# A change to a kernel

A Trainium2 kernel in raw Bass. Each change is traced through the code before it is run; then its result is given, and at the end why.

## The inputs

From the reference program:

~~~python
D_MODEL = 1024
BATCH = 1
SEQ = 1024
DEPTH = 1
D_MIX = D_MODEL
D_A = D_MIX // 2
D_B = D_MIX - D_A
HEAD_DIM = 64
N_GROUPS_A = D_A // HEAD_DIM
N_GROUPS_B = D_B // HEAD_DIM
K_SHORT = 3
K_CONFORMER = 31
K_FFN = 3
D_FF = 2816
D_IN = 3 * D_A + 2 * D_B
RMS_EPS = 1e-6
LN_EPS = 1e-5
DEPTH_2 = 2
N_A = DEPTH_2 // 2
N_B = DEPTH_2 - N_A
EXPAND = 2
A_WIDTH = EXPAND * D_MODEL
POOL_WINDOWS = (2, 4, 8, 16)
N_POOL_GROUPS = len(POOL_WINDOWS)
GROUP_WIDTH = A_WIDTH // N_POOL_GROUPS
N_HEADS = D_MODEL // HEAD_DIM
N_KV_HEADS = max(1, N_HEADS // 8)
GQA_GROUPS = N_HEADS // N_KV_HEADS
B_WIDTH = N_HEADS * HEAD_DIM
WINDOW = 128
BLOCK = 128
N_BUCKETS = 32
MAX_DISTANCE = 128
EPS = 1e-6
NEG_INF = -1e30
_drawn_inputs = setup_inputs
def setup_inputs(seed=0):
    out = dict(first_inputs(seed))
    for name, value in second_inputs(seed + 1).items():
        if name != "x":
            out[name + "_2"] = value
    return out
def setup_inputs(seed=0):
    import zlib
    import numpy as np
    out = dict(_drawn_inputs(seed))
    spreads = {}
    factors = {'conv_b_b': 4.085,
     'ln_b_b': 7.492,
     'norm_g_2': 4.152,
     'ada_b_2': 3.799,
     'a_scale_2': 3.038,
     'kv_norm_g_2': 8.0,
     'kv_ada_b_2': 8.0,
     'b_sinks_2': 64.0,
     'rel_bias_2': 3.25}
    for name, (base, spread) in spreads.items():
        noise = np.random.default_rng([zlib.crc32(name.encode()), seed]).standard_normal(out[name].shape)
        drawn = base * np.exp(spread * noise) if base else spread * noise
        out[name] = __import__('jax').numpy.asarray(drawn.astype(out[name].dtype))
    for name, factor in factors.items():
        out[name] = (out[name] * factor).astype(out[name].dtype)
    return out
~~~

## The kernel

This version passes the check below. Parts that the changes do not touch are left out, as marked.

~~~python
import math
from contextlib import ExitStack
import concourse.bass as bass
from concourse import mybir
P = 128
D = 1024
S = 1024
HALF = S // 2
KT = D // P
DM = 512
MT = DM // P
DFF = 2816
# ... lines 13 to 16 left out
HEADS, HD = 16, 64
BLOCK = 128
NB = S // BLOCK
BUCKETS, MAX_DISTANCE = 32, 128
NEG = -1e30
RLEN = 384
VEC = {}
# ... lines 24 to 33 left out
WINDOW = 192
# ... lines 35 to 45 left out
FFN_SLAB, ROW_SLAB, POOL_SLAB, GROUP_SLAB, ATT_SLAB = 28, 32, 54, 58, 82
POOL_FIRST = POOL_SLAB + 2 * SEVENS
SKIPPED = POOL_FIRST + 14 * GROUPS - ATT_SLAB
# ... lines 49 to 65 left out
POOL_PAIRS = [("z", 2, 0), ("u", 3, 0), ("z", 2, 1), ("u", 3, 1), ("z", 1, 0), ("u", 2, 0), ("z", 1, 1), ("u", 2, 1),
# ... lines 67 to 73 left out
    for n, (kind, g, which) in enumerate(POOL_PAIRS):
# ... lines 75 to 77 left out
    at, plan = 0, {}
# ... lines 79 to 137 left out
    last = SEVEN_TILE + 7 * (SEVENS - 1)
# ... lines 139 to 141 left out
    last = POOL_SEVEN_TILE + 7 * 13
    return (last + 2, last + 4, last + 5, last + 7, last + 7, last + 7)[s] if s < 6 else refill_after(GROUP_SLAB + s)
def refill_after(g, per=0, times=1):
    need = []
    for i in range(times):
        at = g + (per[0] * i if per else 0)
# ... lines 148 to 155 left out
def build(nc, x_in, vec_in, slab_in, ada_in, c_in, rel_in, sink_in, row_scratch, skew_scratch, out):
# ... lines 157 to 159 left out
    with root:
        def sb(scope, name, shape, dt=f32):
            return scope.enter_context(nc.sbuf_tensor(name, shape, dt))
        def sem(name):
            return root.enter_context(nc.semaphore(name))
# ... lines 165 to 171 left out
        zero = sb(root, "zero", [P, 1])
        scrap = sb(root, "scrap", [P, 1])
        sinks = sb(root, "sinks", [P, HEADS])
        neg_top = sb(root, "neg_top", [P, 4, 4])
        total = sb(root, "total", [P, 4, 4])
        ident = sb(root, "ident", [P, P])
# ... lines 178 to 196 left out
        HH = sb(root, "norm_hi", [P, KT, S], f32r)
        HL = sb(root, "norm_lo", [P, KT, S], f32r)
        WH = [sb(root, f"w_hi{n}", [P, 1024], f32r) for n in range(6)]
        WL = [sb(root, f"w_lo{n}", [P, 1024], f32r) for n in range(6)]
        RAW = [sb(root, f"w_raw{n}", [P, 1024]) for n in range(2)]
        with ExitStack() as s:
# ... lines 203 to 206 left out
            by_distance = sb(s, "by_distance", [HEADS, RLEN])
        with ExitStack() as s:
            sb(s, "below_rstd", [P, 7, S])
            RS = sb(s, "mix_rstd", [P, S])
        with ExitStack() as s:
            EXH_RAW = sb(s, "y_back", [P, 6, S])
            EX_RAW = sb(s, "sum_raw", [P, 6, S])
        with ExitStack() as s:
            EXH = sb(s, "sum_hi", [P, 6, S], f32r)
            EXL = sb(s, "sum_lo", [P, 6, S], f32r)
            FIRST_Y = [sb(s, f"first_y_{n}", [P, S], f32r) for n in ("hi", "lo")]
        with ExitStack() as s:
# ... lines 219 to 221 left out
        with ExitStack() as s:
            sb(s, "below_pair_b", [P, 12, S])
            PAIR_B = sb(s, "pair_b", [P, 2, S])
        with ExitStack() as s:
            sb(s, "below_temps", [P, 14, S])
            T = [sb(s, f"temp{n}", [P, 1044]) for n in range(3)]
        with ExitStack() as s:
            Q = sb(s, "q_then_o", [P, KT, S])
# ... lines 230 to 236 stand in the diff
            AZ = sb(s, "att_gate", [P, 2, S])
        C_ACT = T[2][:, 16:16 + D]
# ... lines 239 to 241 left out
        V = [w[:, :].rearrange("p (b c) -> p b c", b=NB) for w in (WH[0], WL[0])]
        PT = [w[:, :].rearrange("p (k h q) -> p k (h q)", k=2, h=4) for w in (WH[1], WL[1])]
        VT = ZR[0]
        QP = Q[:, :, :].rearrange("p (n b) c -> p n (b c)", b=2)
        psum = root.enter_context(nc.psum_tensor("psum", [P, 8, 512], f32))
        bank = [psum[:, n, :] for n in range(8)]
# ... lines 248 to 250 left out
        x_scratch = nc.dram_tensor("stream_scratch", (P, KT, S), f32, kind="Internal").ap()
        p_scratch = nc.dram_tensor("pooled_scratch", (4 * GROUPS, P, S), f32, kind="Internal").ap()
        z_scratch = nc.dram_tensor("pool_gate_scratch", (4 * GROUPS, P, S), f32, kind="Internal").ap()
        y_scratch = nc.dram_tensor("ffn_y_scratch", (FT, P, S), f32, kind="Internal").ap()
# ... lines 255 to 260 left out
        bias_ready = [sem(f"bias_ready{n}") for n in range(4)]
# ... lines 262 to 264 left out
        tiles = sem("tiles")
# ... lines 266 to 303 left out
        set_kept = [sem(f"set_kept{n}") for n in range(3)]
        p_in = [sem(f"p_in{n}") for n in range(2)]
# ... lines 306 to 311 stand in the diff
        sink_negated, sink_set, az_ready = sem("sink_negated"), sem("sink_set"), sem("az_ready")
        mixed_copied = sem("mixed_copied")
        az_done, ay_hi, ay_lo, out_done = sem("az_done"), sem("ay_hi"), sem("ay_lo"), sem("out_done")
        def hs(half):
            return slice(HALF * half, HALF * half + HALF)
        def body(t, half=None):
            return t[:, 16:16 + S] if half is None else t[:, 16 + HALF * half:16 + HALF * half + HALF]
# ... lines 319 to 328 left out
        def quarter(q):
            return slice(HALF + HALF // 2 * q, HALF + HALF // 2 * (q + 1))
# ... lines 331 to 333 left out
            return body(T[2])[:, quarter(q)]
        def quarter_sums(q, e):
# ... lines 336 to 345 stand in the diff
        POOL_LOWS += [(KV, m) for m in (9, 12, 15)] + [(ATT, m) for m in (1, 4, 7, 10, 13)]
        def pool_lows(n, m):
            return sum(APPLIED_BEFORE[o] + i <= APPLIED_BEFORE[n] + m for o, i in POOL_LOWS)
        def dve_lows(n, m):
            return APPLIED_BEFORE[n] + m + 1 - pool_lows(n, m)
        def piece(n, m):
            if n == FFN:
                return X[:, m % 8, hs(m // 8)]
# ... lines 354 to 360 stand in the diff
            return bank[4 + n].rearrange("p (b c) -> p b c", b=4)[:, :, HD * group:HD * group + HD]
        def mixed_part(side, part):
            cols = slice(2 * BLOCK * side, 2 * BLOCK * side + 2 * BLOCK)
            return bank[2][HD * part:HD * part + HD, cols].rearrange("p (a b) -> p a b", a=2)
        def mixed_place(w, side):
            group, sub = divmod(w, 16)
            return QP[HD * side:HD * side + HD, 2 * group:2 * group + 2, BLOCK * sub:BLOCK * sub + BLOCK]
        def query_tile(tile, half=None):
            pair = QP[:, tile // 2, :].rearrange("p (s b q) -> p s b q", b=2, q=HD)
            return pair[:, :, tile % 2, :] if half is None else pair[:, 8 * half:8 * half + 8, tile % 2, :]
        def by_window(row):
# ... lines 372 to 385 stand in the diff
            return 2 * STATS_BEFORE[n] + half + 1
        def gain(n, k):
# ... lines 388 to 461 left out
        block = root.enter_context(nc.Block())
        @block.sync
        def _(sp):
# ... lines 465 to 555 left out
            def keep_pool_pair(n):
                kind, g, which = POOL_PAIRS[n]
# ... lines 558 to 622 left out
            for n in range(2):
                if n:
                    sp.wait_ge(keys_ready, 16)
                keys = slab_in[ATT_SLAB + SKIPPED + n, :, :].rearrange("p (k c) -> p k c", k=KT)[:, :, HD * n:HD * n + HD]
# ... lines 627 to 640 left out
        def _(gp):
# ... lines 642 to 659 left out
            def piece_low(n, m):
# ... lines 661 to 663 left out
                if shift(n, k) is not None:
                    nc.gpsimd.tensor_tensor(src, src, shift(n, k).to_broadcast([P, HALF]), ALU.add).then_inc(pool_shifted, 1)
# ... lines 666 to 682 left out
            nc.gpsimd.memset(ident[:, :], 1.0).then_inc(ident_zero, 1)
# ... lines 684 to 719 left out
            for j in range(MT):
# ... lines 721 to 738 left out
                for half in range(2):
# ... lines 740 to 743 left out
                    nc.gpsimd.tensor_tensor(y, y, body(T[1], half), ALU.mult).then_inc(my_done, 1)
# ... lines 745 to 760 left out
            def weight_sums(n):
                raw = seven_raw(n)
                a11, a12, a21, a22 = raw[0][:, hs(0)], raw[0][:, hs(1)], raw[1][:, hs(0)], raw[1][:, hs(1)]
                s2 = S2_RAW
# ... lines 765 to 772 left out
                nc.gpsimd.tensor_tensor(s2, a22, a11, ALU.subtract).then_inc(sums_made, 1)
                gp.wait_ge(sums_made, 4 * n + 3)
                nc.gpsimd.tensor_tensor(a12, a12, s2, ALU.subtract).then_inc(sums_made, 1)
# ... lines 776 to 813 left out
            piece_low(ATT, 13)
            lows(ATT_SLAB + 6, ATT_SLAB + 8)
# ... lines 816 to 840 stand in the diff
                    straight(g, g + 1)
            straight(ATT_SLAB + 15, ATT_SLAB + 16)
            gp.wait_ge(mixed, 32)
# ... lines 844 to 852 left out
        @block.tensor
        def _(pe):
            def products(dst, terms):
                for n, (wh, wl, xh, xl) in enumerate(terms):
# ... lines 857 to 883 left out
            def freed(j, own, own_base, before):
                if j >= 4:
                    pe.wait_ge(own, own_base + j - 3)
# ... lines 887 to 1102 left out
            def group_down(i, j, slab, gated, last=False):
# ... lines 1104 to 1106 left out
                for m in range(16):
# ... lines 1108 to 1116 left out
                    products(bank[m % 4], [(WH[place][:, cols], WL[place][:, cols],
                                            GYH[:, r, hs(half)], GYL[:, r, hs(half)])
                                           for r, place in enumerate(places)]).then_inc(tiles, 1)
# ... lines 1120 to 1135 left out
            for b in range(NB):
                last = nc.tensor.transpose(bank[4 + b // 4][:, P * (b % 4):P * (b % 4) + P],
                                           VT[:, P * b:P * b + P], ident[:, :])
# ... lines 1139 to 1141 left out
            pe.wait_ge(v_split, 4)
            def second_gate(j):
                pe.wait_ge(slab_ready, ATT_SLAB + 12 + j // 2 + 1)
                pe.wait_ge(top_done, 4 * (31 + j // 2))
                slab_tile(Z_TILE + 4 + j, SLAB_PLACE[ATT_SLAB + 12] + j // 2, j % 2, at=bank[4 + j])
            def gate_step(n):
                tile, k = divmod(n, KT)
                e, half = divmod(tile, 2)
# ... lines 1150 to 1152 left out
                cols = slice(P * k, P * k + P)
# ... lines 1154 to 1158 left out
                if k == KT - 1:
                    last.then_inc(tiles, 1)
            def scores(u):
# ... lines 1162 to 1199 stand in the diff
                    scores(u)
                else:
                    second_gate(u - 32)
# ... lines 1203 to 1207 left out
                if u >= 4:
                    mix_values(u - 4)
                if 3 <= u < 35:
# ... lines 1211 to 1217 stand in the diff
                    pe.wait_ge(o_read, 32)
            t, g, a, d, done = Z_TILE + 8, ATT_SLAB + 14, Z_ACTS + 8, 400, 0
# ... lines 1220 to 1233 left out
            def quarter_spread(q, dst):
                pe.wait_ge(rstd_done, 2 * STATS_BEFORE[FIN2] + 2 + q)
                for b in range(2):
                    last = nc.tensor.transpose(dst[:, P * b:P * b + P],
                                               stat_col[:, 1, 2 * q + b:2 * q + b + 1].to_broadcast([P, P]), ident[:, :])
# ... lines 1239 to 1271 left out
        def _(act):
            loads = [0]
            def weight_hi(g, at, place, refill):
# ... lines 1275 to 1277 left out
                nc.scalar.copy(WH[place][:, :], RAW[at % 2][:, :]).then_inc(w_hi_done, 1)
# ... lines 1279 to 1298 left out
            def mean_root(n, half):
                act.wait_ge(stat_done, 2 * STATS_BEFORE[n] + half + 1)
                bias = eps[:, 2:3] if n == POOL else eps[:, 0:1]
                nc.scalar.activation(stat_col[:, half, :], stat_bank(n, half)[:, 0:4], ACT.Sqrt, bias=bias, scale=1.0 / D).then_inc(root_done, 1)
            def hi(n, m):
                half, k = divmod(m, 8)
                act.wait_ge(norm_done, APPLIED_BEFORE[n] + m + 1)
                if shift(n, k) is None:
                    nc.scalar.copy(HH[:, k, hs(half)], piece(n, m)).then_inc(hi_done, 1)
# ... lines 1308 to 1333 left out
            def read_tile(t, dst, func=ACT.Copy, scale=1.0):
                count, b = t if isinstance(t, tuple) else (t, t % 4)
                act.wait_ge(tiles, count + 1)
                nc.scalar.activation(dst, bank[b], func, scale=scale).then_inc(act_read, 1)
# ... lines 1338 to 1340 left out
            def plain(m):
# ... lines 1342 to 1344 left out
                nc.scalar.activation(HH[:, k, hs(half)], X[:, k, hs(half)], ACT.Identity, bias=zero[:, :],
                                     scale=v("mix_g", k)).then_inc(plain_hi, 1)
# ... lines 1347 to 1351 left out
            for m in range(16):
                plain(m)
                if m == 7:
                    act.wait_ge(raw_ready[1], 16)
                    for part in range(2):
                        nc.scalar.copy(WH[1][:, hs(part)], RAW[1][:, hs(part)]).then_inc(
# ... lines 1358 to 1373 left out
            for half in range(2):
                act.wait_ge(first_scaled, half + 1)
                gate_sigmoid(half)
                nc.scalar.copy(RS[:, hs(half)], bank[4 + half]).then_inc(rstd_kept, 1)
# ... lines 1378 to 1390 left out
            act.dma_start(skew_scratch, row_scratch.unsqueeze(1).to_broadcast([HEADS, P, RLEN])).then_inc(skew_out, 16)
            act.wait_ge(glu_done, 2 * MT)
            def tap(j, n):
                nc.scalar.activation(body(T[min(n, 1)]), T[2][:, 15 + n:15 + n + S], ACT.Identity, bias=zero[:, :],
                                     scale=v("conv_a", 3 * j + n)).then_inc(tap_made, 1)
# ... lines 1396 to 1401 left out
            for j in range(MT):
# ... lines 1403 to 1428 left out
                for half in range(2):
                    act.wait_ge(my_done, 2 * j + half + 1)
                    nc.scalar.copy(MYH[j // 2][:, j % 2, hs(half)], body(T[0], half)).then_inc(my_hi, 1)
            ln_squares(1, 0, 4)
            for half in range(2):
                act.wait_ge(ln_var, half + 1)
                nc.scalar.activation(stat_col[:, half, :], bank[4 + half][:, 0:4], ACT.Sqrt, bias=eps[:, 1:2],
                                     scale=1.0 / DM).then_inc(ln_root, 1)
            for m, (half, j) in enumerate(LN_ORDER):
# ... lines 1438 to 1443 left out
                nc.scalar.activation(c, c, ACT.Silu, bias=v("ln_b", j), scale=v("ln_g", j)).then_inc(ln_silu, 1)
                act.wait_ge(ln_silu, m + 1)
                nc.scalar.copy(MYH[j // 2][:, j % 2, hs(half)], c).then_inc(my_hi, 1)
# ... lines 1447 to 1475 left out
            def s34_cast(n):
                act.wait_ge(tiles, place_free(n, 7, 0))
                act.wait_ge(sums_made, 4 * n + 4)
                nc.scalar.copy(WH[3][:, :], seven_raw(n)[0][:, :]).then_inc(s34_hi, 1)
# ... lines 1480 to 1482 left out
            def y_cast(f):
# ... lines 1484 to 1488 left out
                nc.scalar.copy(y_place(f)[0], ACC).then_inc(f_hi, 1)
            def back_cast(n):
                act.wait_ge(y_back[n % 2], 16 * (n // 2))
                act.wait_ge(tiles, job_free(n))
                for r in range(2):
                    nc.scalar.copy(job_place(n)[0][:, r, :], job_raw(n)[:, r, :]).then_inc(back_hi, 1)
# ... lines 1495 to 1524 left out
            def first_tap(n):
                act.wait_ge(part_added, 7 * n + 5)
                act.wait_ge(*{0: (f_lo, 2), SEVENS - 1: (f_lo, 3)}.get(n, (f_mul, n + 2)))
                nc.scalar.activation(ACC, T[0][:, 15:15 + S], ACT.Identity, bias=zero[:, :],
                                     scale=v("conv_ffn", 3 * (n + 2))).then_inc(tap_made, 1)
# ... lines 1530 to 1591 left out
            def block_cast(dst, src, made):
                act.wait_ge(extra_made, 6 + made)
                nc.scalar.copy(dst, src).then_inc(extra_hi, 1)
            for j, at in enumerate(((0, 0), (1, 0), (0, 1), (1, 1))):
                read_gate(j, at, j)
            def block_copy(n):
                nc.scalar.copy(COPIED_TO[n], corner(HH, *BLOCK_COPIES[n]).bitcast(f32)).then_inc(pool_copied, 1)
# ... lines 1599 to 1621 left out
            def pool_copy(at):
# ... lines 1623 to 1627 left out
                if m == 0:
                    act.wait_ge(p_done, 2 * pooled_before(n) + e)
                    act.wait_ge(part_added, 7 * (SEVENS + n) + 7)
                    nc.scalar.copy(ACC, pair_place(n, e)).then_inc(pool_copied, 1)
                else:
                    act.wait_ge(pool_added, at)
                    nc.scalar.copy(body(T[2]), ACC).then_inc(pool_copied, 1)
# ... lines 1635 to 1641 left out
            def pooled_cast(i, part):
# ... lines 1643 to 1645 left out
                for k in range(2 * part, 2 * part + 2):
                    nc.scalar.copy(HH[:, pooled_place(i, k), :], pooled_raw(i, k)).then_inc(p_hi, 1)
# ... lines 1648 to 1688 left out
            def y_his(first, base, free):
                act.wait_ge(tiles, free)
                for m, (e, half) in enumerate(((0, 0), (1, 0), (0, 1), (1, 1))):
                    act.wait_ge(dve_read, base + m + 1)
                    nc.scalar.copy(GYH[:, e, hs(half)], body(T[1 + e], half)).then_inc(gy_hi, 1)
# ... lines 1694 to 1709 left out
            t = ATT_TILE
            def key_copy(half, m):
                if m == 4:
# ... lines 1713 to 1720 stand in the diff
                if m == 10:
                    act.wait_ge(tiles, t + 2)
                if 10 <= m < 15:
                    key_copy(0, m - 10)
            norm_after_down(KV, 384, between_keys, ATT_SLAB + 2)
            def read_query(t, tile, half):
                act.wait_ge(tiles, t + 1)
                nc.scalar.activation(query_tile(tile, half), by_window(bank[t % 4]), ACT.Copy, scale=HD ** -0.5
# ... lines 1729 to 1737 stand in the diff
                    act.wait_ge(tiles, t + 4)
                if m in (1, 4):
# ... lines 1740 to 1746 left out
            for n in range(4):
                for j, (e, half) in enumerate([(0, 0), (1, 0), (0, 1), (1, 1)] if n == 0 else
# ... lines 1749 to 1752 left out
                        weight_his(ATT_SLAB + 6 + j // 2, ATT_SLAB + 7 + j // 2)
            for n in range(2):
# ... lines 1755 to 1760 stand in the diff
                if u in (7, 15, 23, 31):
                    n = (7, 15, 23, 31).index(u)
                    read_tile((Z_TILE + n, 3), ZR[n // 2][:, hs(n % 2)])
                if u >= 4:
                    w = u - 4
# ... lines 1766 to 1784 stand in the diff
                    for e in range(2):
                        nc.scalar.activation(ZR[e][:, :], ZR[e][:, :], ACT.Silu).then_inc(az_ready, 1)
                if u == 33:
                    for e in range(2):
                        act.wait_ge(az_done, e + 1)
                        nc.scalar.copy(by_window(AYH[:, e, :]), query_tile(e)).then_inc(ay_hi, 1)
            act.wait_ge(o_read, 32)
            t = Z_TILE + 4
            for n in range(1, 4):
# ... lines 1794 to 1799 left out
                for e in range(2):
                    act.wait_ge(az_done, 2 * n + e + 1)
                    nc.scalar.copy(by_window((HH if n == 3 else AYH)[:, e, :]), query_tile(2 * n + e)).then_inc(ay_hi, 1)
# ... lines 1803 to 1809 left out
            def quarter_root(q):
                act.wait_ge(stat_done, 2 * STATS_BEFORE[FIN2] + 2 + q)
                nc.scalar.activation(stat_col[:, 1, 2 * q:2 * q + 2], psum[:, 6:8, 0] if q else bank[5][:, 0:2], ACT.Sqrt,
                                     bias=eps[:, 0:1], scale=1.0 / D).then_inc(root_done, 1)
# ... lines 1814 to 1822 left out
        def _(dve):
            steps = [0]
            def step(ins):
                steps[0] += 1
                ins.then_inc(dve_step, 1)
# ... lines 1828 to 1831 left out
            def scaled(n, m):
# ... lines 1833 to 1842 left out
                nc.vector.scalar_tensor_tensor(piece(n, m), X[:, k, hs(half)], gain(n, k), bank[4 + half],
                                               ALU.mult, ALU.mult).then_inc(norm_done, 1)
            def low(n, m):
# ... lines 1846 to 1850 left out
                if shift(n, k) is None:
                    ins = nc.vector.tensor_tensor(HL[:, k, hs(half)], src, HH[:, k, hs(half)].bitcast(f32), ALU.subtract)
                else:
                    ins = nc.vector.scalar_tensor_tensor(HL[:, k, hs(half)], src, shift(n, k),
                                                         HH[:, k, hs(half)].bitcast(f32), ALU.add, ALU.subtract)
                ins.then_inc(lo_done, 1)
# ... lines 1857 to 1875 left out
            def norm_stream(n, m):
# ... lines 1877 to 1881 left out
                nc.vector.scalar_tensor_tensor(part, part, gain(n, k), r, ALU.mult, ALU.mult).then_inc(stream_normed, 1)
            def add_down(t, b0, d, gate=None, behind=None):
                dve.wait_ge(dve_read, d)
                for j in range(16):
# ... lines 1886 to 1889 left out
                    if gate is None:
                        ins = nc.vector.tensor_tensor(part, src, part, ALU.add)
                    else:
                        ins = nc.vector.scalar_tensor_tensor(part, src, mods[:, gate + e:gate + e + 1], part,
                                                             ALU.mult, ALU.add)
                    ins.then_inc(dve_read, 1)
# ... lines 1896 to 1954 left out
            def conv_taps(first, last):
                for n in range(first, last):
# ... lines 1957 to 1959 left out
                    window = u[:, 1 + tap:1 + tap + S]
# ... lines 1961 to 1995 left out
            def centre(m):
# ... lines 1997 to 1999 left out
                nc.vector.scalar_tensor_tensor(c, bank[4 + half], -1.0 / DM, c, ALU.mult, ALU.add).then_inc(ln_centred, 1)
# ... lines 2001 to 2003 left out
            def ln_scale(m):
# ... lines 2005 to 2008 left out
                nc.vector.tensor_tensor(c, c, bank[4 + half], ALU.mult).then_inc(ln_scaled, 1)
# ... lines 2010 to 2109 left out
            def early_rows(n):
                for row in range(PAIR_ROWS * (n - 1), PAIR_ROWS * n):
# ... lines 2112 to 2114 left out
                    ins = ada_row(ada_early(turn)[:, at, :], row)
# ... lines 2116 to 2206 left out
            def gain_step(j):
# ... lines 2208 to 2211 left out
                elif j < 4:
                    at, scale, base_col = ((0, SCALE0, VEC["norm2_g"]), (KT, SCALEKV, VEC["kv_g"]),
# ... lines 2214 to 2218 left out
                elif j == 5:
                    dve.wait_ge(gains_done, 3)
                    nc.vector.tensor_tensor(gains[:, 0:KT], gains[:, 0:KT], vec[:, VEC["fin1_g"]:VEC["fin1_g"] + KT],
                                            ALU.mult).then_inc(gains_done, 1)
# ... lines 2223 to 2228 left out
            def late_blocks():
                made = [6]
                def block(dst, left, right):
                    made[0] += 1
                    nc.vector.tensor_tensor(dst, left, right, ALU.subtract).then_inc(extra_made, 1)
                def whole(dst, low_rows, half, pair):
                    high = corner(HH, low_rows, half, pair).bitcast(f32)
                    if (low_rows, half, pair) in BLOCK_COPIES:
                        n = BLOCK_COPIES.index((low_rows, half, pair))
                        dve.wait_ge(pool_copied, n + 1)
                        high = COPIED_TO[n]
                    step(nc.vector.tensor_tensor(dst, high, corner(HL, low_rows, half, pair).bitcast(f32), ALU.add))
# ... lines 2241 to 2276 left out
            def pool_step(at):
# ... lines 2278 to 2288 left out
                nc.vector.scalar_tensor_tensor(u[:, edge:S], ACC[:, edge:S], 1.0 / POOL_WINDOWS[g], u[:, edge:S],
                                               ALU.mult, ALU.subtract).then_inc(p_done, 1)
# ... lines 2291 to 2387 left out
            for b in range(2):
                rows = slice(HD * b, HD * b + HD)
                nc.vector.tensor_scalar(sink_rows[rows, :], sinks[rows, :].rearrange("p (n b) -> p n b", b=2)[:, :, b],
                                        -1.0, None, ALU.mult).then_inc(sink_negated, 1)
            for n in range(2):
                for group in range(2):
                    dve.wait_ge(v_hi, 2 * n + 2)
                    nc.vector.tensor_tensor(V[group][:, 4 * n:4 * n + 4, HD:2 * HD], values(n, group),
                                            V[group][:, 4 * n:4 * n + 4, 0:HD].bitcast(f32), ALU.subtract
# ... lines 2397 to 2418 stand in the diff
                    dst = mixed_place(w, side)
                    ins = nc.vector.tensor_tensor(dst, mixed_part(side, 0), dst, ALU.add)
                ins.then_inc(o_read, 1)
            def gated(n):
                for e in range(2):
# ... lines 2424 to 2429 left out
                    nc.vector.tensor_tensor(query_tile(2 * n + e), query_tile(2 * n + e), by_window(z), ALU.mult
# ... lines 2431 to 2437 left out
            for u in range(32 + 4):
# ... lines 2439 to 2442 left out
                if 1 <= u < 33:
                    r = (u - 1) % 4
                    dve.wait_ge(exp_done, u)
                    nc.vector.reciprocal(total[:, r, :], total[:, r, :]).then_inc(inv_done, 1)
                if u >= 4:
                    keep_mixed(u - 4)
                if u == 33:
# ... lines 2450 to 2458 stand in the diff
                first = Z_TILE + 8 + 20 * (n - 1)
                add_down(first, first, 400 + 16 * (n - 1), GATE1)
# ... lines 2461 to 2469 left out
            def quarter_norm(q, e):
# ... lines 2471 to 2473 left out
                nc.vector.scalar_tensor_tensor(part, part, gain(FIN2, e), bank[5 - q][:, 0:256], ALU.mult, ALU.mult
                                               ).then_inc(stream_normed, 1)
            NORM_BEHIND = (21, 22, 23, 24, 26, 28, 30, 32)
            for j in range(40):
# ... lines 2478 to 2483 left out
                nc.vector.scalar_tensor_tensor(part, src, mods[:, GATE1 + e:GATE1 + e + 1], part,
                                               ALU.mult, ALU.add).then_inc(dve_read, 1)
# ... lines 2486 to 2500 left out
def kernel(x, norm_mix_g, w_in, conv_a_w, conv_b_w, conv_b_b, ln_b_g, ln_b_b, w_out, norm_ffn_g, w_gate, w_up,
# ... lines 2502 to 2571 left out
    skew_scratch = nc.dram_tensor("skew_scratch", (HEADS, P, RLEN), f32, kind="Internal").ap()
# ... lines 2573 to 2576 left out
~~~

## The check

Each version is built for the chip and then run in the instruction-level simulator with its race detector on. The run must end, and the outputs must be finite and agree with the reference within bounds. A version can fail by a data race, a semaphore race, a deadlock, NaN or inf, wrong values, a read of memory that it has not written, or a refusal by the build. The simulator fills memory that was never written with NaN and refuses most reads of bytes that still belong to an earlier tile. The race detector takes semaphore waits and drains, with what follows from them, as order. Queue order serves between TensorE's matmuls and transposes, except in the row-tile case below; on another engine it does not order a compute instruction's write after an earlier compute instruction's read, whatever the distance. It also counts as data races, when nothing orders them, two engines on one PSUM bank and 32-partition quadrant, reads included; two matmuls from different row tiles of one tiling mode into one bank and quadrant; and two Pool instructions in which different Q7 cores both read or both write the same 16 partitions, the cores being counted from each operand's start partition. A wait on an engine's compute instruction covers its earlier compute instructions. Most reads of SBUF or PSUM bytes last written under another tensor's name are refused, padding included.

## Change 1, to the kernel above

~~~diff
--- before.py
+++ after.py
@@ -230,7 +230,10 @@
             KD = [sb(s, f"keys{n}", [P, S]) for n in range(2)]
             with ExitStack() as s2:
                 BIAS = sb(s2, "bias", [P, 8, 2 * BLOCK])
-                PB = [sb(s2, f"probs{n}", [P, 4, 2 * BLOCK + 1]) for n in range(4)]
+                PB = [sb(s2, f"probs{n}", [P, 4, WINDOW + 1]) for n in range(4)]
+                with ExitStack() as s3:
+                    PIECES = sb(s3, "late_pieces", [P, S])
+                VS = sb(s2, "values_swapped", [P, NB, P], f32r)
                 ZR = [sb(s2, "gate_raw", [P, S]), KD[0]]
             AYH = sb(s, "att_y_hi", [P, 2, S], f32r)
             AYL = sb(s, "att_y_lo", [P, 2, S], f32r)
@@ -306,6 +309,7 @@
         z_in = [[sem(f"z_in{n}_{half}") for half in range(2)] for n in range(2)]
         v_turned, v_hi, v_split, ident_zero, ident_done = (
             sem(n) for n in ("v_turned", "v_hi", "v_split", "ident_zero", "ident_done"))
+        v_swapped = sem("v_swapped")
         scored, top_done, exp_done, inv_done, normed, turned, turned_hi, turned_split, mixed, o_read = (
             sem(n) for n in ("scored", "top_done", "exp_done", "inv_done", "normed", "turned",
                              "turned_hi", "turned_split", "mixed", "o_read"))
@@ -336,10 +340,18 @@
             return 14 * SUMS_BEFORE[FIN2] + 7 + 7 * q + max(e, 1)
         STAT_AT = {FFN: 12, POOL: 11, KV: 11}
         LN_ORDER = [(half, 2 * pair + e) for pair in range(MT // 2) for half in range(2) for e in range(2)]
-        def first_chunk(u):
-            return 1 if (u % 16) // 2 == 0 else 0
-        def chunks(u, chunk=0):
-            return sum(2 - first_chunk(w) for w in range(u)) + max(0, chunk - first_chunk(u))
+        def parts_of(u):
+            return {0: ("own",), 1: ("whole",)}.get(u % 16, ("whole", "half"))
+        def turned_before(u, part=0):
+            return sum(len(parts_of(w)) for w in range(u)) + min(part, len(parts_of(u)))
+        def normed_before(u):
+            return u + sum(w % 16 == 1 for w in range(u))
+        def key_block(u, kind):
+            return u % 16 // 2 - (kind == ("half" if u % 2 else "whole"))
+        def turned_part(t, kind):
+            return t[0:HD] if kind == "own" else t[:, 0:2 * P] if kind == "half" else t
+        def swaps_before(u):
+            return 2 if u < 16 else 4 if u < 24 else 6
         def sum_place(n, half):
             return SUM_PLAIN[:, hs(half)] if n == FIN1 else body(T[2], half)
         POOL_LOWS = [(FFN, m) for m in (9, 11, 13)] + [(POOL, m) for m in (9, 12, 15)]
@@ -354,7 +366,7 @@
             if (n, m) in POOL_LOWS:
                 at = HALF * (pool_lows(n, m) % 2)
                 if n in (KV, ATT):
-                    return PB[3][:, :, :].rearrange("p a b -> p (a b)")[:, 4 + at:4 + at + HALF]
+                    return PIECES[:, at:at + HALF]
                 return T[1][:, 16 + at:16 + at + HALF]
             return bank[6 + m % 2]
         def values(n, group):
@@ -372,14 +384,22 @@
             return row.rearrange("p (s q) -> p s q", q=HD)
         def hidden(u):
             return max(0, 2 - u % 16) * HD
-        def window_at(u):
-            return HD if u % 2 else 1
-        def sink_at(u):
-            return slice(2 * BLOCK, 2 * BLOCK + 1) if u % 2 else slice(hidden(u), hidden(u) + 1)
-        def window(u):
-            return slice(window_at(u) + hidden(u), window_at(u) + WINDOW)
-        def window_and_sink(u):
-            return slice(HD + hidden(u), 2 * BLOCK + 1) if u % 2 else slice(hidden(u), 1 + WINDOW)
+        def is_second(u, pos):
+            return (pos // 2 + u) % 2
+        def row_of(u, pos):
+            return 2 * (pos % 2) + is_second(u, pos)
+        def score_window(u, pos):
+            return slice(0, WINDOW - hidden(u)) if pos > 1 else slice(hidden(u), WINDOW)
+        def row_window(u, pos):
+            keys = score_window(u, pos)
+            return slice(keys.start, keys.stop) if is_second(u, pos) else slice(keys.start + 1, keys.stop + 1)
+        def row_window_and_sink(u, pos):
+            keys = score_window(u, pos)
+            return slice(keys.start, keys.stop + 1)
+        def sink_columns(u):
+            return (0, 2 * WINDOW + 1) if u % 2 else (hidden(u), 2 * WINDOW + 1 - hidden(u))
+        def probs_flat(u):
+            return PB[u % 4][:, :, :].rearrange("p a b -> p (a b)")
         def stat_bank(n, half):
             return bank[(6 if n == FIN1 else 4) + half]
         def spreads(n, half):
@@ -816,25 +836,34 @@
             straight(ATT_SLAB + 8, ATT_SLAB + 9)
             straight(ATT_SLAB + 9, ATT_SLAB + 10)
             gp.wait_ge(lo_done, dve_lows(ATT, 15))
-            for r in range(4):
-                nc.gpsimd.memset(PB[r][:, :, 0:HD] if r % 2 else PB[r][:, :, 1 + WINDOW:], 0.0)
             gp.wait_ge(sink_negated, 2)
             def set_sinks(u):
                 heads = sink_rows[:, 4 * (u // 16):4 * (u // 16) + 4]
-                nc.gpsimd.tensor_tensor(PB[u % 4][:, :, sink_at(u)], heads.unsqueeze(2),
-                                        zero[:, :].unsqueeze(2).to_broadcast([P, 4, 1]), ALU.add).then_inc(sink_set, 1)
+                for second, at in enumerate(sink_columns(u)):
+                    side = (second + u) % 2
+                    ins = nc.gpsimd.tensor_tensor(probs_flat(u)[:, at:at + 2 * WINDOW + 3:2 * WINDOW + 2],
+                                                  heads[:, 2 * side:2 * side + 2], zero[:, :].to_broadcast([P, 2]), ALU.add)
+                ins.then_inc(sink_set, 1)
             for u in range(4):
                 set_sinks(u)
             for u in range(32):
                 gp.wait_ge(inv_done, u + 1)
                 if u + 4 < 32 and u + 4 != 16:
                     set_sinks(u + 4)
-                probs = PB[u % 4][:, :, window(u)]
-                nc.gpsimd.tensor_tensor(probs, probs,
-                                        total[:, u % 4, :].unsqueeze(2).to_broadcast([P, 4, WINDOW - hidden(u)]),
-                                        ALU.mult).then_inc(normed, 1)
+                pairs = probs_flat(u).rearrange("p (j c) -> p j c", j=2)
+                unit_sums = total[:, u % 4, :].rearrange("p (j s) -> p j s", s=2)
+                width = WINDOW - hidden(u)
+                if u % 16 == 1:
+                    for second, at in enumerate((1, 1 + WINDOW + hidden(u))):
+                        probs = pairs[:, :, at:at + width]
+                        nc.gpsimd.tensor_tensor(probs, probs, unit_sums[:, :, second:second + 1].to_broadcast([P, 2, width]),
+                                                ALU.mult).then_inc(normed, 1)
+                else:
+                    probs = pairs[:, :, 1 + hidden(u):1 + hidden(u) + 2 * width].rearrange("p j (s w) -> p j s w", s=2)
+                    nc.gpsimd.tensor_tensor(probs, probs, unit_sums.unsqueeze(3).to_broadcast([P, 2, 2, width]),
+                                            ALU.mult).then_inc(normed, 1)
                 if u == 14:
-                    gp.wait_ge(turned, chunks(13))
+                    gp.wait_ge(turned, turned_before(13))
                     set_sinks(16)
                 if u in (1, 6, 12, 18, 24):
                     g = ATT_SLAB + {1: 10, 6: 11, 12: 12, 18: 13, 24: 14}[u]
@@ -1162,38 +1191,62 @@
                 group, sub = divmod(u, 16)
                 if u >= 2:
                     pe.wait_ge(top_done, 4 * (u - 1))
-                lo = hidden(u)
-                keys = slice(HD * sub - BLOCK + lo, HD * sub + HD)
                 for pos in range(4):
                     rows = slice(HD * (pos // 2), HD * (pos // 2) + HD)
+                    at = score_window(u, pos)
+                    first = S - HD - HD * sub if pos > 1 else HD * sub - BLOCK
+                    keys = slice(first + at.start, first + at.stop)
                     dst = bank[4 + 2 * (u % 2) + pos // 2]
-                    last = nc.tensor.matmul(dst[:, 256 * (pos % 2) + lo:256 * (pos % 2) + WINDOW],
+                    last = nc.tensor.matmul(dst[:, 256 * (pos % 2) + at.start:256 * (pos % 2) + at.stop],
                                             QP[rows, 2 * group + pos % 2, BLOCK * sub:BLOCK * sub + BLOCK],
                                             KD[group][rows, keys], start=True, stop=True)
                 last.then_inc(scored, 1)
             def turn(u):
-                pe.wait_ge(normed, u + 1)
-                at = 1 - u % 2
-                for chunk in range(first_chunk(u), 2):
+                pe.wait_ge(normed, normed_before(u + 1))
+                for part, kind in enumerate(parts_of(u)):
                     if u:
-                        pe.wait_ge(turned_split, chunks(u - 1, chunk + 1))
-                    for pos in range(4):
-                        last = nc.tensor.transpose(bank[chunk][:, P * pos:P * pos + P],
-                                                   PB[u % 4][:, pos, at + BLOCK * chunk:at + BLOCK * chunk + BLOCK],
-                                                   ident[:, :])
+                        pe.wait_ge(turned_split, turned_before(u - 1, part + 1))
+                    if kind == "half":
+                        for n in range(2):
+                            at = 2 * (WINDOW + 1) * n + 1 + BLOCK
+                            last = nc.tensor.transpose(bank[part][:, P * n:P * n + P], probs_flat(u)[:, at:at + 2 * HD],
+                                                       ident[:, :])
+                    for pos in range(4 if kind != "half" else 0):
+                        second = is_second(u, pos)
+                        if kind == "own":
+                            keys = slice(0, HD) if second else slice(1 + BLOCK, 1 + WINDOW)
+                        else:
+                            keys = slice(HD, WINDOW) if second else slice(1, 1 + BLOCK)
+                        last = nc.tensor.transpose(bank[part][0:HD if kind == "own" else P, P * pos:P * pos + P],
+                                                   PB[u % 4][:, row_of(u, pos), keys], ident[:, :])
                     last.then_inc(turned, 1)
             def mix_values(u):
-                group, rest = divmod(u, 16)
-                blk = rest // 2
-                pe.wait_ge(turned_hi, chunks(u + 1))
+                group, kinds = u // 16, parts_of(u)
+                pe.wait_ge(turned_hi, turned_before(u + 1))
                 if u >= 1:
                     pe.wait_ge(o_read, u)
-                for part in range(2):
-                    for chunk in range(first_chunk(u), 2):
-                        if part:
-                            pe.wait_ge(turned_split, chunks(u, chunk + 1))
-                        last = nc.tensor.matmul(bank[2], V[group][:, blk - 1 + chunk, :], PT[part][:, chunk, :],
-                                                start=(part, chunk) == (0, first_chunk(u)), stop=(part, chunk) == (1, 1))
+                    pe.wait_ge(v_swapped, swaps_before(u))
+                if kinds == ("own",):
+                    nc.tensor.matmul(bank[2], V[group][0:HD, key_block(u, "own"), :], PT[0][0:HD, 0, :], start=True, stop=False)
+                    pe.wait_ge(turned_split, turned_before(u + 1))
+                    nc.tensor.matmul(bank[2], V[group][0:HD, key_block(u, "own"), :], PT[1][0:HD, 0, :], start=False, stop=True
+                                     ).then_inc(mixed, 1)
+                    return
+                for low in range(2):
+                    for side in range(2):
+                        heads = slice(2 * P * side, 2 * P * side + 2 * P)
+                        values = VS if side else V[group]
+                        for part, kind in enumerate(kinds):
+                            if low:
+                                pe.wait_ge(turned_split, turned_before(u, part + 1))
+                            if kind == "whole":
+                                rows, probs = slice(0, P), PT[low][:, part, heads]
+                            else:
+                                rows = slice(0, HD) if side == u % 2 else slice(HD, P)
+                                probs = PT[low][rows, part, 0:2 * P]
+                            last = nc.tensor.matmul(bank[2][:, heads], values[rows, key_block(u, kind), :], probs,
+                                                    start=(low, side, part) == (0, 0, 0),
+                                                    stop=(low, side, part) == (1, 1, len(kinds) - 1))
                 last.then_inc(mixed, 1)
             for u in range(32 + 4):
                 if u < 32:
@@ -1211,7 +1264,7 @@
                     if u == 3:
                         pe.wait_ge(act_read, Z_ACTS)
                     turn(u - 3)
-            pe.wait_ge(turned_split, chunks(32))
+            pe.wait_ge(turned_split, turned_before(32))
             pe.wait_ge(act_read, Z_ACTS + 4)
             def mixed_read(j):
                 if j == 2:
@@ -1713,8 +1766,12 @@
                     read_tile(t + 2 * half + 1, VT[:, hs(half)])
                     return
                 n, side = divmod(m, 2)
-                ins = nc.scalar.copy(KD[n][HD * side:HD * side + HD, hs(half)],
-                                     bank[(t + 2 * half) % 4][HD * n:HD * n + HD, :])
+                keys = bank[(t + 2 * half) % 4][HD * n:HD * n + HD, :]
+                if side:
+                    ins = nc.scalar.copy(KD[n][HD:P, hs(1 - half)].rearrange("p (b k) -> p b k", k=HD)[:, ::-1, :],
+                                         keys.rearrange("p (b k) -> p b k", k=HD))
+                else:
+                    ins = nc.scalar.copy(KD[n][0:HD, hs(half)], keys)
                 if m == 3:
                     ins.then_inc(act_read, 1)
             def between_keys(m):
@@ -1729,9 +1786,14 @@
                                      ).then_inc(act_read, 1)
             def load_bias(n):
                 group, b = divmod(n, 2)
-                act.dma_start(BIAS[HD * b:HD * b + HD, 4 * group:4 * group + 4, 0:WINDOW],
-                              bass.AP(skew_scratch.tensor, skew_scratch.offset + (8 * group + b) * RLEN * P + BLOCK - 1,
-                                      [[RLEN - 1, HD], [2 * RLEN * P, 4], [1, WINDOW]])).then_inc(bias_ready[n], 16)
+                at = skew_scratch.offset + (8 * group + b) * RLEN * P + BLOCK - 1
+                act.dma_start(BIAS[HD * b:HD * b + HD, 4 * group:4 * group + 2, 0:WINDOW],
+                              bass.AP(skew_scratch.tensor, at, [[RLEN - 1, HD], [2 * RLEN * P, 2], [1, WINDOW]])
+                              ).then_inc(bias_ready[n], 16)
+                for block in range(3):
+                    act.dma_start(BIAS[HD * b:HD * b + HD, 4 * group + 2:4 * group + 4, HD * (2 - block):HD * (3 - block)],
+                                  bass.AP(skew_scratch.tensor, at + 4 * RLEN * P + HD * block,
+                                          [[RLEN - 1, HD], [2 * RLEN * P, 2], [1, HD]])).then_inc(bias_ready[n], 16)
             for m in range(16):
                 hi(ATT, m)
                 if m == 5:
@@ -1755,6 +1817,10 @@
                 act.wait_ge(v_turned, n + 1)
                 for group in range(2):
                     nc.scalar.copy(V[group][:, 4 * n:4 * n + 4, 0:HD], values(n, group)).then_inc(v_hi, 1)
+            def swap_values(group, first, last):
+                for side in range(2):
+                    nc.scalar.copy(VS[HD * side:HD * side + HD, first:last, :],
+                                   V[group][HD - HD * side:P - HD * side, first:last, :].bitcast(f32)).then_inc(v_swapped, 1)
             for u in range(32 + 4):
                 if u < 4:
                     read_query(Q_TILE + 12 + u, 6 + u // 2, u % 2)
@@ -1766,19 +1832,25 @@
                     act.wait_ge(mixed, w + 1)
                     for side in range(2):
                         nc.scalar.copy(mixed_place(w, side), mixed_part(side, 1)).then_inc(mixed_copied, 1)
+                if u == 2:
+                    act.wait_ge(v_split, 4)
+                    swap_values(0, 0, NB)
+                if u in (14, 20):
+                    swap_values(1, 4 * (u == 20), 4 * (u == 20) + 4)
                 if 3 <= u < 35:
                     w = u - 3
-                    for chunk in range(first_chunk(w), 2):
-                        act.wait_ge(turned, chunks(w, chunk + 1))
-                        nc.scalar.copy(PT[0][:, chunk, :], bank[chunk]).then_inc(turned_hi, 1)
+                    for part, kind in enumerate(parts_of(w)):
+                        act.wait_ge(turned, turned_before(w, part + 1))
+                        nc.scalar.copy(turned_part(PT[0][:, part, :], kind), turned_part(bank[part], kind)).then_inc(turned_hi, 1)
                 if u < 32:
                     act.wait_ge(sink_set, 19 if u == 16 else u + 1)
                     for pos in range(4):
                         act.wait_ge(top_done, 4 * u + pos + 1)
-                        probs = PB[u % 4][:, pos, window_and_sink(u)]
+                        row = row_of(u, pos)
+                        probs = PB[u % 4][:, row, row_window_and_sink(u, pos)]
                         ins = nc.scalar.activation(probs, probs, ACT.Exp,
-                                                   bias=neg_top[:, u % 4, pos:pos + 1], scale=-1.0,
-                                                   accum_out=total[:, u % 4, pos:pos + 1])
+                                                   bias=neg_top[:, u % 4, row:row + 1], scale=-1.0,
+                                                   accum_out=total[:, u % 4, row:row + 1])
                     ins.then_inc(exp_done, 1)
                 if u == 32:
                     act.wait_ge(act_read, Z_ACTS + 4)
@@ -2397,22 +2469,23 @@
                                             ).then_inc(v_split, 1)
             def soften(u):
                 group, rest = divmod(u, 16)
-                r, lo = u % 4, hidden(u)
+                r = u % 4
                 if rest == 0:
                     for b in range(2):
-                        dve.wait_ge(bias_ready[2 * group + b], 16)
+                        dve.wait_ge(bias_ready[2 * group + b], 64)
                 dve.wait_ge(scored, u + 1)
                 if u >= 4:
-                    dve.wait_ge(turned, chunks(u - 3))
+                    dve.wait_ge(turned, turned_before(u - 3))
                 if u == 0:
                     dve.wait_ge(sink_negated, 2)
                 for pos in range(4):
                     at = 4 * group + pos
-                    scores = bank[4 + 2 * (u % 2) + pos // 2][:, 256 * (pos % 2) + lo:256 * (pos % 2) + WINDOW]
-                    nc.vector.tensor_tensor_reduce(out=PB[r][:, pos, window(u)], in0=scores,
-                                                   in1=BIAS[:, at, lo:WINDOW], scale=-1.0,
+                    row, keys = row_of(u, pos), score_window(u, pos)
+                    scores = bank[4 + 2 * (u % 2) + pos // 2][:, 256 * (pos % 2) + keys.start:256 * (pos % 2) + keys.stop]
+                    nc.vector.tensor_tensor_reduce(out=PB[r][:, row, row_window(u, pos)], in0=scores,
+                                                   in1=BIAS[:, at, keys], scale=-1.0,
                                                    scalar=sink_rows[:, at:at + 1], op0=ALU.add, op1=ALU.min,
-                                                   accum_out=neg_top[:, r, pos:pos + 1]).then_inc(top_done, 1)
+                                                   accum_out=neg_top[:, r, row:row + 1]).then_inc(top_done, 1)
             def keep_mixed(w):
                 for side in range(2):
                     dve.wait_ge(mixed_copied, 2 * w + side + 1)
@@ -2450,9 +2523,10 @@
                     gated(0)
                 if 3 <= u < 35:
                     w = u - 3
-                    for chunk in range(first_chunk(w), 2):
-                        dve.wait_ge(turned_hi, chunks(w, chunk + 1))
-                        nc.vector.tensor_tensor(PT[1][:, chunk, :], bank[chunk], PT[0][:, chunk, :].bitcast(f32),
+                    for part, kind in enumerate(parts_of(w)):
+                        dve.wait_ge(turned_hi, turned_before(w, part + 1))
+                        nc.vector.tensor_tensor(turned_part(PT[1][:, part, :], kind), turned_part(bank[part], kind),
+                                                turned_part(PT[0][:, part, :], kind).bitcast(f32),
                                                 ALU.subtract).then_inc(turned_split, 1)
             dve.wait_ge(o_read, 32)
             for n in range(1, 3):
~~~

### Trace

1. Hunks in order.
 - PB narrows to [P,4,193]; PIECES and VS are allocated at one address.
 - `v_swapped` is added.
 - `turned_before`, `normed_before`, `key_block` and `swaps_before` replace `chunks`.
 - `piece` uses PIECES.
 - Window helpers change.
 - Pool loses its memsets, sets sinks with two instructions, and normalises pairs.
 - PE changes `scores`, `turn` and `mix_values` (banks 0, 1, 2, 4-7).
 - ACT reverses key blocks in the upper half of KD, loads bias with four DMAs, fills VS, and casts parts.
 - DVE changes `soften` and the split.

2. Space. PB was 4 x 4112 = 16448 B. Now 4 x 3088 = 12352, plus VS 4096, is 16448 B. With 32-byte padding both sums are 16512. So `gate_raw` does not move. PIECES starts 12352 B past PB[0] unpadded, close to where old `PB[3]` flat element 4 lay (12336 + 16). No new tenant is disturbed.

3. Row layout. One pair is 386 columns.
 - u=0, hidden 128: pos 0,1 are first, window flat 129..193, sink 128. pos 2,3 are second, `score_window` 0..64, flat 193..257, sink 257. `sink_columns` gives (128, 257).
 - u=1, hidden 64: pos 2,3 are first, 1..129, sink 0. pos 0,1 are second, 257..385, sink 385.
 - u=2: 1..193 and 193..385, sinks 0 and 385.
 The strided sink slice from 385 hits 385 and 771 of 772 elements. Heads `2*side` match the rows. Every byte Exp reads comes from `soften` or `set_sinks`, so the missing memsets leave no unwritten read there.

4. Normalising. u=1 and 17 use starts 1 and 257, width 128, with two increments. u=0 and 16 start at 129 over 2 x 64; the others start at 1 over 2 x 192. `total` is indexed by row = 2j+s, as `unit_sums` splits it. Three free dimensions suit the three 3-D patterns the Trainium skill gives this instruction form. `normed_before(2)` = 3 = 1 + 2; `normed_before(18)` = 20. These agree with the Pool count.

5. Does `set_sinks(u+4)` hit columns that `turn(u)` still reads? For sinks 0 and 385 no transpose touches them: whole reads 1..129 and 257..385, half 129..257. u=16 needs 128 and 257, which unit 12 does read; `gp.wait_ge(turned, turned_before(13))` precedes it. The 19th increment is `set_sinks(16)`, as ACT expects. PE reaches `turn(12)` without needing anything Pool does after u=13, so there is no cycle.

6. Reversed keys. For half 0, block b goes to 8+7-b = 15-b; half 1 fills the low half likewise. Scores for pos>1 start at 960-64*sub: sub=0 reads 960..1024, sub=2 832..1024, sub=15 0..192. Column blocks are then own, previous, second previous. Bias block 0 (second previous) goes to columns 128..192, matching, at head offset `4 * RLEN * P`. Four DMAs make 64, and `soften` waits for 64, the full count. The `[:, ::-1, :]` write is a step inside the partition; no rule cited by the Trainium skill excludes a negative step.

7. Transposed parts against values.
 - u even, side 0: whole = sub-2, sub-1, in block sub/2-1 natural order. Half at partitions 0..63 = own, lower half of block sub/2; rows 0:64 of V.
 - u even, side 1: whole columns 64..192 = sub-1, sub-2, the swapped order VS holds. Half at 64..127 = own; VS[64:128] = V[0:64].
 - u odd, side 1: whole = sub, sub-1 in VS order of block sub//2. Half = sub-2 at rows 0:64; VS there holds the upper half, and sub-2 is odd.
 - u odd, side 0: whole = sub-1, sub natural; half = sub-2 at rows 64:128 of V.
 - u=0 uses V[0:64, 0] for all four positions.
 Head columns `P * pos` and `P * n` agree with `heads`.

8. Accumulation in bank 2. `start` is only at (0,0,0): it clears the bits of the bank, the side 0 half adds, the side 1 whole finds clear bits and overwrites, and later ones add. This is the first-matmul-only idiom in the Trainium skill's PSUM page.

9. Row tiles. For u=2 side 0 half uses rows 0:64 and side 1 half rows 64:128, both into bank 2. Is that a conflict of row tiles? The loop is low, side, part, so a 128-row whole matmul lies between every two half matmuls of different tiles. That is a different tiling mode occupying all rows, so queue order links half to whole and whole to half. Across units `pe.wait_ge(o_read, u)` intervenes. This is the least certain point, since it rests on how order through the whole matmul is counted.

10. VS lifetime. ACT first writes VS at u=2, over PIECES. ACT already waited for `sink_set` at u=0, and Pool increments that after `piece_low(ATT, 13)` and after the wait on `lo_done`; those lows consume HH, so ACT's own `hi` reads precede too. `v_split` >= 4 orders the reads of V. At u=14 ACT has waited for `mixed` >= 11; blocks 0..3 of group 0 are last read by unit 9 (half: 4-1=3). At u=20 `mixed` >= 17 covers unit 15 for blocks 4..7. PE waits 2, 4, 6; unit 23 reads block 3 at most, unit 24 needs 6. VS is wholly written in both partition halves under its name before unit 1 reads it.

11. PSUM and PT reuse. `turn(u)` part 0 waits for the split of u-1; u=2 part 1 waits for `turned_before(1, 2)` = 2, which exists. ACT writes PT for w after `mixed` >= w; DVE writes after `mixed_copied` for w-1. `soften(u)` waits for `turned_before(u-3)`, covering unit u-4 in the same PB slot. Bank 1 is read only in columns 0..256, which the half transposes write. No circular wait appears: ACT's swaps at 14 and 20 precede PE's needs at loop trips 20 and 28.

12. Remaining operands. ACT moving 64 partitions between starts 0 and 64 matches the existing key copies. VS is f32r, written by ACT from already split values, so values are unchanged. Early readers of KD's other half stand in left-out lines.

13. Weighing: no fault was found. The riskiest new access is the pair of half matmuls from opposite row tiles into bank 2, closed by the `for part, kind in enumerate(kinds)` order that puts a whole matmul between them. The reversed slice is second. The forecast is a pass, with a race on bank 2 the likeliest alternative.

Verdict before the run: it passes the check (chance of passing: 77 in 100).

### Result

The version failed with a data race.

~~~text
PsumBankConflict: PSUM bank conflict (core 0): PE WRITE(psum) and the earlier PE WRITE(psum) both use PSUM bank 2, partitions 0-31, and nothing orders them: the earlier instruction is PE instruction #7456 and engine PE is only synchronized with PE instructions through #7444. PSUM collision: two Tensor Engine matmuls from different row tiles (stationary operands at SBUF partitions 0 and 64, tiling mode 64x128) write the same PSUM bank quadrant (partitions 0-127 and 0-127) without ordering. The PE array runs different row tiles of one tiling mode concurrently; on trn2 this is NRT error 1004 (PSUM_COLLISION) at 4 or more fp32 columns per matmul and silently wrong sums at 1-2 columns.
Prior Instruction I-10490 :  PE Matmult out=[dt.float32@psum_set+1024:[[4096, 128], [1, 256]]] in=[dt.float32r@w_hi1_set+512:[[1024, 64], [1, 256]], dt.float32r@w_hi0_set+128:[[1024, 64], [1, 128]]] start_tensor_calc=False stop_tensor_calc=False tile_size=(64, 128) tile_position=(0, 0) 
Current Instruction I-10492 :  PE Matmult out=[dt.float32@psum_set+1280:[[4096, 128], [1, 256]]] in=[dt.float32r@w_hi1_set+66048:[[1024, 64], [1, 256]], dt.float32r@values_swapped_set+65664:[[1024, 64], [1, 128]]] start_tensor_calc=False stop_tensor_calc=False tile_size=(64, 128) tile_position=(64, 0) 
~~~

## Trying a fix

The message names two writes to bank 2. I-10490 uses `PT[0]` at +512, part 1, and `V[0]` at +128, key block 1: unit 2, side 0, `rows` 0:64. I-10492 uses partition 64 of `PT[0]` and of `VS`: side 1, `rows` 64:128. Both are in mode 64x128. Only the side 1 whole matmul stands between them, and PE is synchronized only through #7444, before #7456. Step 9 took that matmul for order; in this check it gives none. The line `rows = slice(0, HD) if side == u % 2 else slice(HD, P)` set this off. With `low` outside `side`, every unit that has a half part switches row tile three times. A repair here is a completion wait or an explicit drain at each switch; putting `side` outside leaves one. `scores` uses separate banks for its row tiles, and `o_read` orders successive units.

~~~diff
--- before.py
+++ after.py
@@ -311,4 +311,5 @@
             sem(n) for n in ("v_turned", "v_hi", "v_split", "ident_zero", "ident_done"))
         v_swapped = sem("v_swapped")
+        side_mixed = sem("side_mixed")
         scored, top_done, exp_done, inv_done, normed, turned, turned_hi, turned_split, mixed, o_read = (
             sem(n) for n in ("scored", "top_done", "exp_done", "inv_done", "normed", "turned",
@@ -1233,8 +1234,11 @@
                                      ).then_inc(mixed, 1)
                     return
-                for low in range(2):
-                    for side in range(2):
-                        heads = slice(2 * P * side, 2 * P * side + 2 * P)
-                        values = VS if side else V[group]
+                for side in range(2):
+                    heads = slice(2 * P * side, 2 * P * side + 2 * P)
+                    values = VS if side else V[group]
+                    if side:
+                        last.then_inc(side_mixed, 1)
+                        pe.wait_ge(side_mixed, u - group)
+                    for low in range(2):
                         for part, kind in enumerate(kinds):
                             if low:
~~~

Both low passes of a side share one row tile, and side 1 starts only after side 0's last matmul has completed, so the switch is ordered. `u - group` counts units 1 to 15 as 1 to 15 and 17 to 31 as 16 to 30, since units 0 and 16 return early. Each column keeps its order of sums, and `start` stays first. The new risks are one more semaphore and an earlier wait for `turned_split`, which DVE reaches independently. A pass is likely. Chance of passing: 82 in 100.

The patched version passed the check.

The run confirms that one wait on `side_mixed` between the sides orders the row tiles; the patched version was not run on a chip. The fault is cured and the change is kept. Given up is queuing side 1's first pass before `turned_split` is reached. The wait also holds side 1's whole matmul, and units 1 and 17, which have no half part, take it too. No other place needs mending.

## Why change 1 failed

The check excepts row tiles from queue order, and the Trainium skill's PSUM page leaves synchronising different row tiles on one bank to software; disjoint columns do not help. Before the change every matmul of `mix_values` used all 128 rows, so there was one row tile. The skill reports error 1004, and silently wrong sums at 1-2 columns, for colliding row tiles of one tiling mode. Here a full-height matmul stands between the two halves in the queue, and whether they would still collide on a chip was not run.

The trace in hindsight. Step 9 found the exact pair, then assumed that two queue-order links, half to whole and whole to half, chain into an order between the halves, while calling this the least certain point.

In the loop of change 1, the only waits inside a two-part unit after its first matmul are on `turned_split`. That is DVE's progress on the probabilities and says nothing of an earlier half matmul finishing. Looking for a wait on the first half's own completion would have found none, since only the unit's final matmul carries an increment.

Step 13 then named the `enumerate(kinds)` order as the closing line, though it ranked a bank 2 race as the likeliest alternative. The patched version keeps the counts of steps 5 and 10, and they hold on a recount.

To carry over. When a change splits a contraction into matmuls on different row tiles, such as rows 0:64 and 64:128, that write one PSUM bank and quadrant, look for a drain, or a semaphore wait on the first tile's matmul, on a later TensorE matmul or transpose, or on what follows from one of these (as `o_read` does here), before the other tile writes. A full-height matmul between them did not count as order in this check.
